# A change to a kernel

A Trainium2 kernel in Tile. Each change is traced through the code before it is run; then its result is given, and at the end why.

## The inputs

From the reference program:

~~~python
D_MODEL = 2048
BATCH = 1
SEQ = 128
DEPTH = 1
DEC_BATCH = 1
DEC_SEQ = 512
PAST_LEN = 128
GRID_W = 64
D_MIX = D_MODEL
D_CONV = D_MIX // 2
D_RNN = D_MIX - D_CONV
D_IN = 2 * D_CONV + 2 * D_RNN
CONV_W = 31
LRU_CONV_W = 4
LRU_BLOCKS = 16
LRU_BLK = D_RNN // LRU_BLOCKS
LRU_C = 8.0
N_KEYS = 128
N_EXPERTS = N_KEYS * N_KEYS
PEER_HEADS = 8
PEER_TOPK = 16
D_KEY = 128
TOKEN_BLOCK = 128
ALPHA = (2.0 * DEPTH) ** 0.25
BETA = (8.0 * DEPTH) ** -0.25
kernel_name = "hymba_conformer_rglru_peer_step"
_first_inputs = setup_inputs
_narrow_inputs = setup_inputs
~~~

The reference program's inputs, by name, type and shape:

~~~text
x_prompt: float32 [1, 128, 2048]
x_sample: float32 [1, 512, 2048]
state_rglru: float32 [1, 1, 2, 1024]
c: float32 [1, 2048]
c_ctx: float32 [2048]
w_ada: float32 [1, 2048, 12288]
b_ada: float32 [1, 12288]
w_in: float32 [1, 2048, 4096]
conv_w: float32 [1, 31, 1024]
conv_b: float32 [1, 1024]
conv_ln_g: float32 [1, 1024]
conv_ln_b: float32 [1, 1024]
lru_conv_w: float32 [1, 4, 1024]
lru_conv_b: float32 [1, 1024]
lru_wa: float32 [1, 2, 16, 64, 64]
lru_ba: float32 [1, 2, 1024]
lru_wx: float32 [1, 2, 16, 64, 64]
lru_bx: float32 [1, 2, 1024]
lru_lam: float32 [1, 2, 1024]
w_out: float32 [1, 2048, 2048]
ln1_g: float32 [1, 2048]
ln1_b: float32 [1, 2048]
w_query: float32 [1, 2048, 2048]
sub_keys: float32 [1, 8, 2, 128, 128]
peer_u: float32 [1, 16384, 2048]
peer_v: float32 [1, 16384, 2048]
ln2_g: float32 [1, 2048]
ln2_b: float32 [1, 2048]
~~~

## The kernel

This version passes the check below. Parts that the changes do not touch are left out, as marked.

~~~python
from contextlib import ExitStack
import concourse.bass as bass
import concourse.tile as tile
from concourse import mybir
from concourse._compat import with_exitstack
F32 = mybir.dt.float32
F32R = mybir.dt.float32r
U32 = mybir.dt.uint32
AF = mybir.ActivationFunctionType
ALU = mybir.AluOpType
AX = mybir.AxisListType
D = 2048
KT = 16
NB_TOK = 256
NA_TOK = 384
NG2 = 64
ND = 512 - NG2
NT = 5
GAP = 143
W = 655
ALPHA = 2.0 ** 0.25
EPS = 1e-6
PSUM = bass.MemoryType.PSUM
DRAM = bass.MemoryType.DRAM
P_CONVW, P_CONVB, P_CLG, P_CLB, P_LCW, P_LCB, P_BA, P_BX, P_LAM, P_H0 = 0, 31, 32, 33, 34, 38, 39, 41, 43, 45
NPAR = 47
@with_exitstack
def layer_kernel(ctx: ExitStack, tc: tile.TileContext, i: dict, y_p: bass.AP, y_s: bass.AP, st_o: bass.AP):
    nc = tc.nc
    V, S, G, T, Q = nc.vector, nc.scalar, nc.gpsimd, nc.tensor, nc.sync
    def pool(stack, name, bufs=1, **kw):
        return stack.enter_context(tc.tile_pool(name=name, bufs=bufs, **kw))
    dram = pool(ctx, "dram", space=DRAM)
    x1_d = dram.tile([NT * 128, D], F32, name="x1_d")
    u2_d = [dram.tile([128, D], F32, name=f"u2_d{t}") for t in range(2)]
    NBLK_T = ND // 32
    g_d = [dram.tile([128, 128, 32], F32, name=f"g_d{b}") for b in range(NBLK_T)]
    mod_d = {s: dram.tile([2, D], F32, name=f"mod_d{s}") for s in (2, 3, 4, 5)}
    const = pool(ctx, "const")
    ident = const.tile([128, 128], F32, name="ident")
    iota = const.tile([128, 128], F32, name="iota")
    Q.dma_start(ident, i["consts"][:, 0:128])
    Q.dma_start(iota, i["consts"][:, 128:256])
    par = const.tile([128, 8, NPAR], F32, name="par")
    Q.dma_start(par, i["par"])
    neghalf = const.tile([128, 1], F32, name="neghalf")
    V.memset(neghalf, -0.5)
    ones = const.tile([128, 128], F32, name="ones")
    V.memset(ones, 1.0 / 1024.0)
    sp4 = const.tile([128, 8, 2], F32, name="sp4")
    sp8n = const.tile([128, 8, 2], F32, name="sp8n")
    hla = pool(ctx, "hla", 2)
    w_p = pool(ctx, "w", 2)
    def split(raw, eng=None):
        n = raw.shape[1:]
        hi = w_p.tile([128, *n], F32R, name="whi", tag="whi")
        lo = w_p.tile([128, *n], F32R, name="wlo", tag="wlo")
        S.copy(hi, raw)
        (eng or V).tensor_tensor(lo, raw, hi.bitcast(F32), op=ALU.subtract)
        return hi, lo
    more = []
    def load_w(src):
        p = w_p
        if more:
            more.append(more.pop(0))
            p = more[0]
        raw = p.tile([128, *src.shape[1:]], F32, name="wraw", tag="wraw", bufs=3)
        Q.dma_start(raw, src)
        return raw
    marks = []
    def mm3(out, ah, al, bh, bl, first, last):
        T.matmul(out, ah, bh, start=first, stop=False)
        T.matmul(out, ah, bl, start=False, stop=False)
        return T.matmul(out, al, bh, start=False, stop=last)
    def ln_stats(p, x):
        n = x.shape[0]
        st = p.tile([128, 4, 6], F32, name="bst", tag="bst", bufs=2)[0:n]
        for q in range(4):
            V.bn_stats(st[:, q, :], x[:, q * 512:(q + 1) * 512])
        mv = p.tile([128, 2], F32, name="bmv", tag="bmv", bufs=2)[0:n]
        V.bn_aggr(mv, st)
        r = p.tile([128, 1], F32, name="rstd", tag="rstd", bufs=3)[0:n]
        V.tensor_scalar(r, mv[:, 1:2], EPS, None, op0=ALU.add)
        G.tensor_tensor(r, r, neghalf[0:n], op=ALU.pow)
        return mv[:, 0:1], r
    es_ps = ExitStack()
    ps_ada = pool(es_ps, "ps_ada", 1, space=PSUM)
    ps_mm = pool(es_ps, "ps_mm", 5, space=PSUM)
    ps_tp = pool(es_ps, "ps_tp", 2, space=PSUM)
    es_hlb = ExitStack()
    hlb = pool(es_hlb, "hlb", 2)
    es_y = ExitStack()
    ybig = pool(es_y, "ybig", 1)
    def tp_bank():
        return ps_tp.tile([128, 512], F32, name="tp", tag="tp")
    def mm_bank():
        return ps_mm.tile([128, 512], F32, name="mm", tag="mm")
    ccs = const.tile([128, KT, 2], F32, name="ccs")
    sT = const.tile([128, KT, 32], F32, name="sT")
    Q.dma_start(ccs, i["cc"])
    V.memset(sT, 0.0)
    sgc = const.tile([128, KT, 2], F32, name="sgc")
    S.activation(sgc, ccs, AF.Sigmoid)
    V.tensor_tensor(sT[:, :, 0:2], sgc, ccs, op=ALU.mult)
    modT = {s: const.tile([128, KT, 2], F32, name=f"modT{s}") for s in (0, 1)}
    def ada_finish(bank, s):
        ba = const.tile([128, 512], F32, name="ba", tag="ba", bufs=1)
        Q.dma_start(ba, i["b_ada"][:, s, :])
        mrow = const.tile([128, 512], F32, name="mrow", tag="mrow", bufs=1)
        V.tensor_tensor(mrow, bank, ba, op=ALU.add)
        if s in (1, 4):
            V.tensor_scalar(mrow, mrow, 1.0, None, op0=ALU.add)
        if s in (0, 1):
            tp = tp_bank()
            for b in range(4):
                T.transpose(tp[:, b * 128:(b + 1) * 128], mrow[:, b * 128:(b + 1) * 128], ident)
            V.tensor_copy(
                modT[s].rearrange("p (j b) g -> p b j g", b=4),
                tp.rearrange("p (b j r) -> p b j r", b=4, j=4)[:, :, :, 0:2],
            )
        else:
            for j in range(4):
                Q.dma_start(mod_d[s][:, j * 512:(j + 1) * 512], mrow[32 * j:32 * j + 2, :])
    w_ada = i["w_ada"]
    def ada_gen(s, p):
        bank = ps_ada.tile([128, 512], F32, name="adab", tag="adab")
        for kt in range(KT):
            was = []
            for h in range(2):
                wa = p.tile([128, 1024], F32, name="wa", tag="wa")
                Q.dma_start(wa, w_ada[kt * 128:(kt + 1) * 128, s * 2048 + h * 1024:s * 2048 + (h + 1) * 1024])
                was.append(wa)
            for j in range(4):
                T.matmul(
                    bank[32 * j:32 * j + 32, :],
                    sT[:, kt, :],
                    was[j // 2][:, (j % 2) * 512:(j % 2 + 1) * 512],
                    start=(kt == 0),
                    stop=(kt == KT - 1),
                    tile_position=(0, 32 * j),
                )
            yield
        ada_finish(bank, s)
        yield
    uhi_b = hlb.tile([128, KT, NB_TOK], F32R, name="uhi_b", tag="hlb")
    ulo_b = hlb.tile([128, KT, NB_TOK], F32R, name="ulo_b", tag="hlb")
    uhi_a = hla.tile([128, KT, ND], F32R, name="uhi_a", tag="hla")
    ulo_a = hla.tile([128, KT, ND], F32R, name="ulo_a", tag="hla")
    with ExitStack() as es:
        adp = pool(es, "ada0", 4)
        xp = pool(es, "xp", 2)
        xnT = ybig.tile([128, KT, 640], F32, name="xnT", tag="ybig")
        for t in range(NT):
            x = xp.tile([128, D], F32, name="x", tag="x")
            if t == 0:
                Q.dma_start(x, i["x_prompt"][0])
            else:
                Q.dma_start(x, i["x_sample"][0, (t - 1) * 128:t * 128])
                for n, c0 in (("er", 0), ("ec", 1024)):
                    e = xp.tile([128, 1024], F32, name="pos", tag="pos", bufs=1)
                    for h in range(2):
                        Q.dma_start(e[h * 64:(h + 1) * 64], i["ec"] if n == "ec" else i["er"][2 * (t - 1) + h:2 * (t - 1) + h + 1].broadcast_to([64, 1024]))
                    V.tensor_tensor(x[:, c0:c0 + 1024], x[:, c0:c0 + 1024], e, op=ALU.add)
            mu, rs = ln_stats(xp, x)
            xn = x
            V.tensor_scalar(xn, x, mu, rs, op0=ALU.subtract, op1=ALU.mult)
            for q in range(4):
                tp = tp_bank()
                for b in range(4):
                    k = 4 * q + b
                    T.transpose(tp[:, b * 128:(b + 1) * 128], xn[:, k * 128:(k + 1) * 128], ident)
                S.copy(xnT[:, 4 * q:4 * q + 4, t * 128:(t + 1) * 128], tp.rearrange("p (b n) -> p b n", b=4))
        for s in (1, 0):
            for _ in ada_gen(s, adp):
                pass
        sc, sh = modT[1], modT[0]
        for k in range(KT):
            V.tensor_scalar(xnT[:, k, 0:128], xnT[:, k, 0:128], sc[:, k, 0:1], sh[:, k, 0:1], op0=ALU.mult, op1=ALU.add)
            V.tensor_scalar(xnT[:, k, 128:640], xnT[:, k, 128:640], sc[:, k, 1:2], sh[:, k, 1:2], op0=ALU.mult, op1=ALU.add)
            S.copy(uhi_b[:, k, :], xnT[:, k, 0:256])
            S.copy(uhi_a[:, k, 0:NA_TOK], xnT[:, k, 256:640])
            V.tensor_tensor(ulo_b[:, k, :], xnT[:, k, 0:256], uhi_b[:, k, :].bitcast(F32), op=ALU.subtract)
            V.tensor_tensor(ulo_a[:, k, 0:NA_TOK], xnT[:, k, 256:640], uhi_a[:, k, 0:NA_TOK].bitcast(F32), op=ALU.subtract)
    def proj(src, mt, hl):
        hi_b, lo_b, hi_a, lo_a = hl
# ... lines 186 to 201 left out
    def gapped(ap, off):
        b = ap[:, off:off + 2 * GAP].rearrange("p (a n) -> p a n", n=GAP)[:, :, 0:128]
        a = ap[:, off + GAP + 128:off + GAP + 512]
        return b, a
    def two(ap):
        return ap.rearrange("p (a n) -> p a n", n=128)
    with ExitStack() as es:
        ada_p = pool(es, "ada1", 2)
        tmp = pool(es, "tmp", 11)
        wgp = pool(es, "wgp", 1)
        ybuf = ybig.tile([128, KT, W], F32, name="ybuf", tag="ybig")
        ns = const.tile([128, 16], F32, name="ns")
        def tt(name):
            return tmp.tile([128, 688], F32, name=name, tag="tmp")
        adas = [g for s in (2, 4, 3, 5) for g in [ada_gen(s, ada_p)]]
        def ada_step(n):
            for _ in range(n):
                while adas:
                    try:
                        next(adas[0])
                        break
                    except StopIteration:
                        adas.pop(0)
        lam = par[:, :, P_LAM:P_LAM + 2]
        sm = [const.tile([128, 8, 2], F32, name=f"sm{n}") for n in range(4)]
        V.tensor_scalar(sm[0], lam, -1.0, None, op0=ALU.mult)
        V.tensor_tensor(sm[1], lam, sm[0], op=ALU.min)
        S.activation(sm[1], sm[1], AF.Exp)
        V.tensor_scalar(sm[2], sm[1], 2.0, None, op0=ALU.add)
        V.reciprocal(sm[2], sm[2])
        V.tensor_tensor(sm[1], sm[1], sm[2], op=ALU.mult)
        V.tensor_tensor(sm[2], sm[1], sm[1], op=ALU.mult)
        V.memset(sm[3], 1.0 / 19.0)
        for n in range(8, -1, -1):
            V.tensor_tensor(sm[3], sm[3], sm[2], op=ALU.mult)
            V.tensor_scalar(sm[3], sm[3], 1.0 / (2 * n + 1), None, op0=ALU.add)
        V.tensor_tensor(sm[3], sm[3], sm[1], op=ALU.mult)
        V.tensor_scalar(sm[0], sm[0], 0.0, 4.0, op0=ALU.max, op1=ALU.mult)
        V.scalar_tensor_tensor(sp4, sm[3], 8.0, sm[0], op0=ALU.mult, op1=ALU.add)
        V.tensor_scalar(sp8n, sp4, -2.0, None, op0=ALU.mult)
        u1 = (uhi_b, ulo_b, uhi_a, ulo_a)
        for c in range(8):
# ... lines 244 to 248 left out
            pb, pa = proj(i["w_in"], c, u1)
            ada_step(3 if c < 4 else 2)
            z = tt("z")
            zb, za = gapped(z, 15)
# ... lines 253 to 257 left out
            co = ybuf[:, c, :]
            V.tensor_scalar(co, z[:, 0:W], par[:, c, 0:1], par[:, c, P_CONVB:P_CONVB + 1], op0=ALU.mult, op1=ALU.add)
            for k in range(1, 31):
                V.scalar_tensor_tensor(co, z[:, k:k + W], par[:, c, k:k + 1], co, op0=ALU.mult, op1=ALU.add)
            if c == 1:
                csum = tt("csum")[:, 0:W]
# ... lines 264 to 267 left out
        def ch_mean(src):
            banks = [tp_bank(), tp_bank()]
            for b, (o, n) in zip(banks, halves):
                T.matmul(b[:, 0:n], ones, src[:, o:o + n], start=True, stop=True)
            return banks
        def conv_norm():
            banks = ch_mean(csum)
            for c in range(8):
                for b, (o, n) in zip(banks, halves):
# ... lines 277 to 318 left out
        def rnn(c):
            xr = xrs.pop(c)
            wg = wgp.tile([128, 4, 128], F32, name="wg", tag="wg")
# ... lines 322 to 332 left out
            for d in range(2):
                th = tt("th")[:, 0:W]
                S.activation(th, gates[2 * d], AF.Tanh, scale=sp4[:, c, d:d + 1])
                ths.append(th)
            for d in range(2):
                S.activation(gates[2 * d], gates[2 * d], AF.Exp, scale=sp8n[:, c, d:d + 1])
            sqs_ = []
            for d in range(2):
                sq = tt("sq")[:, 0:W]
                S.activation(sq, ths[d], AF.Sqrt)
                sqs_.append(sq)
            hs = []
            for d in range(2):
                e0, ix, th, sq = gates[2 * d], gates[2 * d + 1], ths[d], sqs_[d]
                V.tensor_scalar(e0, e0, 0.5, 0.5, op0=ALU.mult, op1=ALU.add)
                V.scalar_tensor_tensor(th, th, 1.0, e0, op0=ALU.add, op1=ALU.mult)
                V.scalar_tensor_tensor(th, th, -2.0, e0, op0=ALU.add, op1=ALU.mult)
                G.tensor_tensor(ix, ix, xr, op=ALU.mult)
                V.tensor_tensor(sq, sq, th, op=ALU.mult)
                V.tensor_scalar(th, th, -2.0, -1.0, op0=ALU.mult, op1=ALU.add)
                V.scalar_tensor_tensor(ix, sq, -2.0, ix, op0=ALU.mult, op1=ALU.mult)
                h0 = par[:, c, P_H0 + d:P_H0 + d + 1]
                if d == 0:
                    V.tensor_tensor_scan(sq[:, 0:128], th[:, 0:128], ix[:, 0:128], 0.0, ALU.mult, ALU.add)
                    V.tensor_tensor_scan(sq[:, GAP:W], th[:, GAP:W], ix[:, GAP:W], h0, ALU.mult, ALU.add)
                    V.tensor_copy(ns[:, c:c + 1], sq[:, 127:128])
                else:
                    V.tensor_tensor_scan(sq[:, 127::-1], th[:, 127::-1], ix[:, 127::-1], 0.0, ALU.mult, ALU.add)
                    V.tensor_tensor_scan(sq[:, W - 1:GAP - 1:-1], th[:, W - 1:GAP - 1:-1], ix[:, W - 1:GAP - 1:-1], h0, ALU.mult, ALU.add)
                    V.tensor_copy(ns[:, 8 + c:9 + c], sq[:, 0:1])
                hs.append(sq)
            for o, n in ((0, 128), (GAP, 512)):
                (V if c == 7 else G).tensor_tensor(hs[0][:, o:o + n], hs[0][:, o:o + n], hs[1][:, o:o + n], op=ALU.add)
            pb, pa = proj(i["w_in"], 16 + c, u1)
            ada_step(2)
# ... lines 368 to 372 left out
            for o, n in ((0, 128), (GAP, 512)):
                V.tensor_tensor(yr[:, o:o + n], hs[0][:, o:o + n], tg[:, o:o + n], op=ALU.mult)
        rnn_in(0)
        for c in range(8):
            if c < 7:
                rnn_in(c + 1)
            rnn(c)
            if c == 0:
                conv_norm()
        ada_step(1000)
        tp = tp_bank()
        T.transpose(tp[0:16, 0:128], ns, ident)
        nso = const.tile([16, 128], F32, name="nso")
        V.tensor_copy(nso, tp[0:16, 0:128])
        Q.dma_start(st_o.rearrange("a b d (c p) -> (a b d c) p", p=128), nso)
        yhi_b = hlb.tile([128, KT, NB_TOK], F32R, name="yhi_b", tag="hlb")
        ylo_b = hlb.tile([128, KT, NB_TOK], F32R, name="ylo_b", tag="hlb")
        yhi_a = hla.tile([128, KT, ND], F32R, name="yhi_a", tag="hla")
        ylo_a = hla.tile([128, KT, ND], F32R, name="ylo_a", tag="hla")
        for k in range(KT):
            yb, ya = (ybuf[:, k, 0:2 * GAP].rearrange("p (a n) -> p a n", n=GAP)[:, :, 0:128], ybuf[:, k, GAP + 128:W])
            S.copy(two(yhi_b[:, k, :]), yb)
            S.copy(yhi_a[:, k, 0:NA_TOK], ya)
            V.tensor_tensor(two(ylo_b[:, k, :]), yb, two(yhi_b[:, k, :].bitcast(F32)), op=ALU.subtract)
            V.tensor_tensor(ylo_a[:, k, 0:NA_TOK], ya, yhi_a[:, k, 0:NA_TOK].bitcast(F32), op=ALU.subtract)
    es_y.close()
    rout = pool(ctx, "rout", 1, side="right")
    ids = rout.tile([128, 2, 128], U32, name="ids")
    gts = rout.tile([128, NT, 128], F32, name="gts")
    ij = rout.tile([128, NT - 1, 2, 128], F32, name="ij")
    es_r = ExitStack()
    rp = pool(es_r, "rp", 1, side="right")
    es_c = ExitStack()
    cp = pool(es_c, "cp", 1, side="right")
    es_cb = ExitStack()
    cpb = pool(es_cb, "cpb", 1, side="right")
    x1 = [(cpb if t < 2 else cp).tile([128, D], F32, name=f"x1_{t}") for t in range(NT)]
    def load_x(t):
        if t == 0:
            Q.dma_start(x1[0], i["x_prompt"][0])
            return
        Q.dma_start(x1[t], i["x_sample"][0, (t - 1) * 128:t * 128])
        for n, c0 in (("er", 0), ("ec", 1024)):
            e = cp.tile([128, 1024], F32, name="bc", tag="bc", bufs=2)
            for h in range(2):
                hs = slice(h * 64, (h + 1) * 64)
                Q.dma_start(e[hs], i["ec"] if n == "ec" else i["er"][2 * (t - 1) + h:2 * (t - 1) + h + 1].broadcast_to([64, 1024]))
            G.tensor_tensor(x1[t][:, c0:c0 + 1024], x1[t][:, c0:c0 + 1024], e, op=ALU.add)
    rr = [0]
    def alt(pattern):
        rr[0] += 1
        return pattern[rr[0] % len(pattern)]
    def w_out(yh, yl, ts, pattern, ngs, rate=0.0):
        for ng in ngs:
            cs = slice(ng * 512, (ng + 1) * 512)
            g1b = {}
            for g in sorted({min(t, 1) for t in ts}):
                g1b[g] = cp.tile([128, 512], F32, name="g1b", tag="g1b", bufs=2)
                Q.dma_start(g1b[g], mod_d[2][g:g + 1, cs].broadcast_to([128, 512]))
            banks = [mm_bank() for _ in ts]
            for kq in range(8):
                raw = load_w(i["w_out"][kq * 256:(kq + 1) * 256, cs].rearrange("(k p) n -> p k n", p=128))
                wh, wl = split(raw, alt(pattern))
                for kk in range(2):
                    k = 2 * kq + kk
                    for n in range(len(ts)):
                        sl = slice(n * 128, (n + 1) * 128)
                        mk = mm3(banks[n], yh[:, k, sl], yl[:, k, sl], wh[:, kk, :], wl[:, kk, :], k == 0, k == KT - 1)
                if rate:
                    marks.append(mk)
                    pace(rate)
            for n, t in enumerate(ts):
                if ng == 0:
                    load_x(t)
                tm = cp.tile([128, 512], F32, name="tm", tag="tm", bufs=1)
                V.tensor_tensor(tm, banks[n], g1b[min(t, 1)], op=ALU.mult)
                V.scalar_tensor_tensor(x1[t][:, cs], x1[t][:, cs], ALPHA, tm, op0=ALU.mult, op1=ALU.add)
    def norm(p, x):
        mu, rs = ln_stats(p, x)
        nm = p.tile([128, 1], F32, name="nm", tag="nm", bufs=2)
        V.tensor_scalar(nm, mu, rs, -1.0, op0=ALU.mult, op1=ALU.mult)
        S.activation(x, x, AF.Identity, scale=rs, bias=nm)
    def affine(x, g, b):
        for h in range(2):
            cs = slice(h * 1024, (h + 1) * 1024)
            gt_ = cp.tile([128, 1024], F32, name="bc", tag="bc", bufs=2)
            Q.dma_start(gt_, g[:, cs].broadcast_to([128, 1024]))
            bt_ = cp.tile([128, 1024], F32, name="bc", tag="bc", bufs=2)
            Q.dma_start(bt_, b[:, cs].broadcast_to([128, 1024]))
            V.tensor_tensor(x[:, cs], x[:, cs], gt_, op=ALU.mult)
            (G if h else V).tensor_tensor(x[:, cs], x[:, cs], bt_, op=ALU.add)
# ... lines 464 to 483 left out
    def top16(vals, idx, src, n):
        V.max(vals[:, 0:8], src)
        V.max_index(idx[:, 0:8], vals[:, 0:8], src)
        s2 = rp.tile([128, 128], F32, name="s2", tag="s2", bufs=1)
        V.match_replace(s2[:, 0:n], vals[:, 0:8], src, -3.0e38)
        V.max(vals[:, 8:16], s2[:, 0:n])
        V.max_index(idx[:, 8:16], vals[:, 8:16], s2[:, 0:n])
    def query(uh, ul, ts, pattern, heads, rate=0.0):
        nt = len(ts)
        N = nt * 128
        o = OFF if ts[0] else 0
        def rt(shape, name, dt=F32, bufs=2):
            return rp.tile([128, *shape], dt, name=name, tag=name, bufs=bufs)
# ... lines 497 to 572 left out
    TB, TA = (0, 1), (2, 3, 4)
    w_out(yhi_b, ylo_b, TB, (V,), range(4))
    u2hi_b = hlb.tile([128, KT, NB_TOK], F32R, name="u2hi_b", tag="hlb")
    u2lo_b = hlb.tile([128, KT, NB_TOK], F32R, name="u2lo_b", tag="hlb")
# ... lines 577 to 581 left out
    u2hi_a = hla.tile([128, KT, ND], F32R, name="u2hi_a", tag="hla")
    u2lo_a = hla.tile([128, KT, ND], F32R, name="u2lo_a", tag="hla")
    OFF = ND - NA_TOK
# ... lines 585 to 590 left out
    gp = pool(ctx, "gp", 1)
    def row_tile(name):
        return gp.tile([128, D], F32, name=name, tag="rows", bufs=2)
    def bcast(src, name, n=128):
        r = row_tile(name)
        Q.dma_start(r[0:n], src.broadcast_to([n, D]))
        return r[0:n]
    def finish(acc, g, out):
        n = acc.shape[0]
        mu, rs = ln_stats(gp, acc)
        V.tensor_scalar(acc, acc, mu, rs, op0=ALU.subtract, op1=ALU.mult)
        V.tensor_tensor(acc, acc, bcast(i["ln2_g"], "lg2", n), op=ALU.mult)
        V.tensor_tensor(acc, acc, bcast(i["ln2_b"], "lb2", n), op=ALU.add)
        Q.dma_start(out, acc)
    def resid(acc, peer, g, row0):
        n = acc.shape[0]
        V.tensor_tensor(acc, peer, bcast(mod_d[5][g:g + 1, :], "g2b", n), op=ALU.mult)
        x1t = row_tile("x1t")
        Q.dma_start(x1t[0:n], x1_d[row0:row0 + n, :])
        V.scalar_tensor_tensor(acc, x1t[0:n], ALPHA, acc, op0=ALU.mult, op1=ALU.add)
    NBLK = 16
    def gather_gen():
        def gather(src, idx):
            r = row_tile("rows")
            d = G.indirect_dma_start(out=r, out_offset=None, in_=src, in_offset=bass.IndirectOffsetOnAxis(ap=idx, axis=0))
            if len(marks) > LAG:
                tc.add_manual_dep(d.ins, marks[-1 - LAG].ins.name,
                                  mybir.DependencyInfo(mybir.DependencyClass.Sync, mybir.DependencyReason.DATA), reason="pace")
            return r
        ctxs = {}
        def setup(t):
            u = gp.tile([128, D], F32, name="urow", tag="urow", bufs=1)
            acc = gp.tile([128, D], F32, name="gacc", tag="gacc", bufs=1)
            coef = gp.tile([128, 128], F32, name="coef", tag="coef", bufs=2)
            dots = gp.tile([128, 128], F32, name="dots", tag="dots", bufs=2)
# ... lines 626 to 628 left out
            else:
                id2 = gp.tile([128, 64], U32, name="id2", bufs=1)
                gt2 = gp.tile([128, 64], F32, name="gt2", bufs=1)
# ... lines 632 to 636 left out
                idx, gt_ = id2, gt2
            return u, acc, coef, dots, idx, gt_
        def ustep(t, p):
            if t not in ctxs:
                ctxs[t] = setup(t)
            u, _, coef, dots, idx, gt_ = ctxs[t]
            r = gather(i["peer_u"], idx[:, p:p + 1])
            V.scalar_tensor_tensor(r, r, 1.0, u, op0=ALU.mult, op1=ALU.mult, accum_out=dots[:, p:p + 1])
            if p % NBLK == NBLK - 1:
                sl = slice(p + 1 - NBLK, p + 1)
                S.activation(coef[:, sl], dots[:, sl], AF.Gelu_apprx_tanh)
                V.tensor_tensor(coef[:, sl], coef[:, sl], gt_[:, sl], op=ALU.mult)
        def vstep(t, p):
            _, acc, coef, _, idx, _ = ctxs[t]
            r = gather(i["peer_v"], idx[:, p:p + 1])
            if p == 0:
                V.tensor_scalar(acc, r, coef[:, 0:1], None, op0=ALU.mult)
            else:
                V.scalar_tensor_tensor(acc, r, coef[:, p:p + 1], acc, op0=ALU.mult, op1=ALU.add)
            if t == 0 and p == 127:
                resid(acc, acc, 0, 0)
                finish(acc, 0, y_p[0])
            if t == 1 and p == 63:
                up = row_tile("up")
                Q.dma_start(up[0:NG2], acc[NG2:2 * NG2])
                acc = acc[0:NG2]
                V.tensor_tensor(acc, acc, up[0:NG2], op=ALU.add)
                resid(acc, acc, 1, 128)
                finish(acc, 1, y_s[0, 0:NG2])
        seq = [(0, p) for p in range(128)] + [(1, p) for p in range(64)]
        for n in range(len(seq) + NBLK):
            if n < len(seq):
                ustep(*seq[n])
                yield
            if n >= NBLK:
                vstep(*seq[n - NBLK])
                yield
    R_OUT, R_Q, R_A, R_V, R_SV = 0.8, 0.5, 0.8, 0.6, 0.75
    gg = gather_gen()
    LAG = 2
    due = [0.0]
    def pace(n):
        due[0] += n
        while due[0] >= 1.0:
            due[0] -= 1.0
            next(gg, None)
    query(u2hi_a, u2lo_a, TA, (G,), range(8), R_Q)
    es_r.close()
    es_ps.close()
    NS = 48
    ahead = []
    gep = pool(ctx, "gep", 2)
    ps_s = pool(ctx, "ps_s", 2, space=PSUM)
    def s_half(sps, e, half, rate):
        raw = load_w(i["peer_uT"][e, :, half * 8:half * 8 + 8, :])
        wh, wl = split(raw, G)
        for kk in range(8):
            k = half * 8 + kk
            T.matmul(sps, wh[:, kk, :], u2hi_a[:, k, :], start=(k == 0), stop=False)
            T.matmul(sps, wh[:, kk, :], u2lo_a[:, k, :], start=False, stop=False)
            mk = T.matmul(sps, wl[:, kk, :], u2hi_a[:, k, :], start=False, stop=(k == KT - 1))
        marks.append(mk)
        pace(rate)
    def s_stage(e, rate):
        sps = ps_s.tile([128, ND], F32, name="sps", tag="sps")
        for half in range(2):
            s_half(sps, e, half, rate)
            yield None
        ge = gep.tile([128, ND], F32, name="ge", tag="ge")
        S.activation(ge, sps, AF.Gelu_apprx_tanh)
        yield ge
    def ahead_gen():
        for e in range(NS):
            for ge in s_stage(e, R_A):
                if ge is None:
                    yield
            d_ = dram.tile([128, ND], F32, name=f"ge_d{e}")
            Q.dma_start(d_, ge)
            ahead.append(d_)
    ag = ahead_gen()
    with ExitStack() as es:
        sp_ = pool(es, "gst", 2)
        ps_t = pool(es, "ps_t", 1, space=PSUM)
        ps_g = pool(es, "ps_g", 4, space=PSUM)
        for blk in range(NBLK_T):
            td, n0 = divmod(blk * 32 + OFF, 128)
            if n0 == 0 or blk == 0:
                tp = ps_t.tile([128, 512], F32, name="tpg", tag="tpg")
                T.transpose(tp[:, 0:128], ij[:, td, 0, :], ident)
                T.transpose(tp[:, 128:256], ij[:, td, 1, :], ident)
                T.transpose(tp[:, 256:384], gts[:, td + 1, :], ident)
                ijgT = sp_.tile([128, 3, 128], F32, name="ijgT", tag="ijgT")
                S.copy(ijgT, tp[:, 0:384].rearrange("p (a n) -> p a n", a=3))
                nij = sp_.tile([128, 2, 128], F32, name="nij", tag="nij")
                V.tensor_scalar(nij[:, 0], ijgT[:, 0], -1.0, None, op0=ALU.mult)
                V.tensor_scalar(nij[:, 1], ijgT[:, 2], -1.0, None, op0=ALU.mult)
            st = sp_.tile([128, 128, 32], F32, name="gst", tag="gst")
            for t4 in range(8):
                bank = ps_g.tile([128, 4, 128], F32, name="gps", tag="gps")
                for tt_ in range(4):
                    n = n0 + t4 * 4 + tt_
                    A = sp_.tile([128, 128], F32, name="A", tag="A", bufs=6)
                    B = sp_.tile([128, 128], F32, name="B", tag="B", bufs=6)
                    if n % 3:
                        S.activation(A, iota, AF.Abs, bias=nij[:, 0, n:n + 1])
                        S.activation(A, A, AF.Relu, scale=nij[:, 1, n:n + 1], bias=ijgT[:, 2, n:n + 1])
                    else:
                        V.tensor_scalar(A, iota, ijgT[:, 0, n:n + 1], ijgT[:, 2, n:n + 1], op0=ALU.is_equal, op1=ALU.mult)
                    V.tensor_scalar(B, iota, ijgT[:, 1, n:n + 1], None, op0=ALU.is_equal)
                    T.matmul(bank[:, tt_, :], B, A, start=True, stop=True)
                S.copy(st[:, :, t4 * 4:t4 * 4 + 4], bank.rearrange("p t i -> p i t"))
                next(ag, None)
            Q.dma_start(g_d[blk], st)
        for _ in ag:
            pass
    with ExitStack() as es:
        dp = pool(es, "dp", 1)
        ps_v = pool(es, "ps_v", 4, space=PSUM)
        vaccT = dp.tile([128, KT, ND], F32, name="vaccT")
        CI = 8
        for q in range(128 // CI):
            wt = []
            for ii in range(CI):
                e = q * CI + ii
                if ii % 4 == 0:
                    gt = dp.tile([128, 4, NBLK_T, 32], F32, name="gt", tag="gt", bufs=1)
                    for b in range(NBLK_T):
                        Q.dma_start(gt[:, :, b, :], g_d[b][:, e:e + 4, :])
                if e < NS:
                    ge = gep.tile([128, ND], F32, name="ge", tag="ge")
                    Q.dma_start(ge, ahead[e])
                else:
                    ge = list(s_stage(e, R_SV))[-1]
                V.tensor_tensor(ge, ge, gt[:, ii % 4].rearrange("p b t -> p (b t)"), op=ALU.mult)
                eh = dp.tile([128, ND], F32R, name="eh", tag="eh", bufs=CI + 1)
                el = dp.tile([128, ND], F32R, name="el", tag="el", bufs=CI + 1)
                S.copy(eh, ge)
                V.tensor_tensor(el, ge, eh.bitcast(F32), op=ALU.subtract)
                wt.append((eh, el))
            for cb in range(8):
                cs = slice(cb * 256, (cb + 1) * 256)
                banks = [ps_v.tile([128, 512], F32, name="vps", tag="vps") for _ in range(2)]
                for i4 in range(CI // 4):
                    e = q * CI + 4 * i4
                    raw = load_w(i["peer_v"][e * 128:(e + 4) * 128, cs].rearrange("(i p) n -> p i n", p=128))
                    vh, vl = split(raw, G)
                    for x in range(4):
                        ii = 4 * i4 + x
                        eh, el = wt[ii]
                        for d2 in range(2):
                            ds_ = slice(d2 * 128, (d2 + 1) * 128)
                            mk = mm3(banks[d2][:, 0:ND], vh[:, x, ds_], vl[:, x, ds_], eh, el, ii == 0, ii == CI - 1)
                    marks.append(mk)
                    pace(R_V if e < NS else R_SV)
                for d2 in range(2):
                    if q == 0:
                        S.copy(vaccT[:, 2 * cb + d2, :], banks[d2][:, 0:ND])
                    else:
                        V.tensor_tensor(vaccT[:, 2 * cb + d2, :], vaccT[:, 2 * cb + d2, :], banks[d2][:, 0:ND], op=ALU.add)
        pace(10000)
        CW = 112
        for c in range(ND // CW):
            acc = gp.tile([128, D], F32, name="facc", tag=("gacc", "urow")[c % 2])[0:CW]
            for k4 in range(4):
                bank = ps_v.tile([128, 512], F32, name="vps", tag="vps")
                for b in range(4):
                    T.transpose(bank[0:CW, b * 128:(b + 1) * 128], vaccT[:, 4 * k4 + b, c * CW:(c + 1) * CW], ident)
                S.copy(acc[:, k4 * 512:(k4 + 1) * 512], bank[0:CW, :])
            resid(acc, acc, 1, 128 + NG2 + c * CW)
            finish(acc, 1, y_s[0, NG2 + c * CW:NG2 + (c + 1) * CW])
def _arrays(inp):
    import numpy as np
    a = {}
    f = lambda k: np.asarray(inp[k])
    a["x_prompt"], a["x_sample"] = f("x_prompt"), f("x_sample")
    a["cc"] = np.stack([f("c_ctx").reshape(KT, 128), f("c").reshape(KT, 128)], -1).transpose(1, 0, 2)
    a["w_ada"] = f("w_ada")[0]
    ba = f("b_ada").reshape(6, 4, 512)
    bp = np.zeros((4, 32, 6, 512), np.float32)
    for g in range(2):
        bp[:, g] = ba.transpose(1, 0, 2)
    a["b_ada"] = bp.reshape(128, 6, 512)
    a["w_in"] = f("w_in")[0].reshape(KT, 128, 32, 128).transpose(2, 1, 0, 3)
    a["w_out"] = f("w_out")[0]
    a["w_query"] = f("w_query")[0].reshape(KT, 128, 16, 128).transpose(2, 1, 0, 3)
    a["keysT"] = f("sub_keys")[0].reshape(16, 128, 128).transpose(2, 0, 1)
    rows = [f("conv_w")[0], f("conv_b"), f("conv_ln_g"), f("conv_ln_b"), f("lru_conv_w")[0], f("lru_conv_b"),
            f("lru_ba")[0], f("lru_bx")[0], f("lru_lam")[0], f("state_rglru").reshape(2, 1024)]
    a["par"] = np.concatenate(rows, 0).reshape(NPAR, 8, 128).transpose(2, 1, 0)
    wg = np.zeros((2, 64, 8, 2, 2, 2, 64), np.float32)
    for m, k in enumerate(("lru_wa", "lru_wx")):
        w = f(k)[0].reshape(2, 8, 2, 64, 64)
        for b in range(2):
            wg[b, :, :, :, m, b, :] = w[:, :, b].transpose(2, 1, 0, 3)
    a["wg"] = wg.reshape(128, 8, 4, 128)
    a["peer_u"], a["peer_v"] = f("peer_u")[0], f("peer_v")[0]
    a["peer_uT"] = a["peer_u"].reshape(128, 128, KT, 128).transpose(0, 3, 2, 1)
    for k in ("ln1_g", "ln1_b", "ln2_g", "ln2_b"):
        a[k] = f(k)
    om = (1.0 / (10000.0 ** (np.arange(512, dtype=np.float32) / np.float32(512)))).astype(np.float32)
    for k, n in (("er", 8), ("ec", 64)):
        p = np.arange(n, dtype=np.float32)[:, None] * om
        a[k] = np.concatenate([np.sin(p), np.cos(p)], -1).astype(np.float32)
    a["consts"] = np.concatenate([np.eye(128, dtype=np.float32), np.tile(np.arange(128, dtype=np.float32), (128, 1))], 1)
    return {k: np.ascontiguousarray(v) for k, v in a.items()}
_OUTS = {"y_prompt": (1, 128, 2048), "y_sample": (1, 512, 2048), "new_state": (1, 1, 2, 1024)}
def _program(arrays):
    import concourse.bacc as _bacc
    nc = _bacc.Bacc("TRN2", target_bir_lowering=False, num_devices=1)
    aps = {k: nc.dram_tensor("in_" + k, a.shape, mybir.dt.from_np(a.dtype), kind="ExternalInput").ap() for k, a in arrays.items()}
    outs = [nc.dram_tensor(k, s, F32, kind="ExternalOutput").ap() for k, s in _OUTS.items()]
    with tile.TileContext(nc) as tc:
        layer_kernel(tc, aps, *outs)
    return nc
def kernel(**inputs):
    from concourse.bass_utils import run_bass_kernel_spmd as _run
    arrays = _arrays(inputs)
    nc = _program(arrays)
    r = _run(nc, [{"in_" + k: a for k, a in arrays.items()}], core_ids=[0])
    return tuple(r.results[0][k] for k in _OUTS)
~~~

## The check

Each version is built for the chip and then run in the instruction-level simulator with its race detector on. The run must end, and the outputs must be finite and agree with the reference within bounds. A version can fail by a data race, a semaphore race, a deadlock, NaN or inf, wrong values, a read of memory that it has not written, or a refusal by the build. The simulator fills memory that was never written with NaN and refuses most reads of bytes that still belong to an earlier tile. Tile gives a tile its slot at its first write; tiles of one tag take their slots in the order in which the code first writes them, while other ready work may be reordered; a deadlock over slots is found when the kernel is built.

## Change 1, to the kernel above

~~~diff
--- before.py
+++ after.py
@@ -41,14 +41,16 @@
     iota = const.tile([128, 128], F32, name="iota")
     Q.dma_start(ident, i["consts"][:, 0:128])
     Q.dma_start(iota, i["consts"][:, 128:256])
-    par = const.tile([128, 8, NPAR], F32, name="par")
+    es_k = ExitStack()
+    kc = pool(es_k, "kc", side="right")
+    par = kc.tile([128, 8, NPAR], F32, name="par")
     Q.dma_start(par, i["par"])
     neghalf = const.tile([128, 1], F32, name="neghalf")
     V.memset(neghalf, -0.5)
-    ones = const.tile([128, 128], F32, name="ones")
+    ones = kc.tile([128, 128], F32, name="ones")
     V.memset(ones, 1.0 / 1024.0)
-    sp4 = const.tile([128, 8, 2], F32, name="sp4")
-    sp8n = const.tile([128, 8, 2], F32, name="sp8n")
+    sp4 = kc.tile([128, 8, 2], F32, name="sp4")
+    sp8n = kc.tile([128, 8, 2], F32, name="sp8n")
     hla = pool(ctx, "hla", 2)
     w_p = pool(ctx, "w", 2)
     def split(raw, eng=None):
@@ -95,18 +97,18 @@
         return ps_tp.tile([128, 512], F32, name="tp", tag="tp")
     def mm_bank():
         return ps_mm.tile([128, 512], F32, name="mm", tag="mm")
-    ccs = const.tile([128, KT, 2], F32, name="ccs")
-    sT = const.tile([128, KT, 32], F32, name="sT")
+    ccs = kc.tile([128, KT, 2], F32, name="ccs")
+    sT = kc.tile([128, KT, 32], F32, name="sT")
     Q.dma_start(ccs, i["cc"])
     V.memset(sT, 0.0)
-    sgc = const.tile([128, KT, 2], F32, name="sgc")
+    sgc = kc.tile([128, KT, 2], F32, name="sgc")
     S.activation(sgc, ccs, AF.Sigmoid)
     V.tensor_tensor(sT[:, :, 0:2], sgc, ccs, op=ALU.mult)
-    modT = {s: const.tile([128, KT, 2], F32, name=f"modT{s}") for s in (0, 1)}
+    modT = {s: kc.tile([128, KT, 2], F32, name=f"modT{s}") for s in (0, 1)}
     def ada_finish(bank, s):
-        ba = const.tile([128, 512], F32, name="ba", tag="ba", bufs=1)
+        ba = kc.tile([128, 512], F32, name="ba", tag="ba", bufs=1)
         Q.dma_start(ba, i["b_ada"][:, s, :])
-        mrow = const.tile([128, 512], F32, name="mrow", tag="mrow", bufs=1)
+        mrow = kc.tile([128, 512], F32, name="mrow", tag="mrow", bufs=1)
         V.tensor_tensor(mrow, bank, ba, op=ALU.add)
         if s in (1, 4):
             V.tensor_scalar(mrow, mrow, 1.0, None, op0=ALU.add)
@@ -210,7 +212,7 @@
         tmp = pool(es, "tmp", 11)
         wgp = pool(es, "wgp", 1)
         ybuf = ybig.tile([128, KT, W], F32, name="ybuf", tag="ybig")
-        ns = const.tile([128, 16], F32, name="ns")
+        ns = kc.tile([128, 16], F32, name="ns")
         def tt(name):
             return tmp.tile([128, 688], F32, name=name, tag="tmp")
         adas = [g for s in (2, 4, 3, 5) for g in [ada_gen(s, ada_p)]]
@@ -223,7 +225,7 @@
                     except StopIteration:
                         adas.pop(0)
         lam = par[:, :, P_LAM:P_LAM + 2]
-        sm = [const.tile([128, 8, 2], F32, name=f"sm{n}") for n in range(4)]
+        sm = [kc.tile([128, 8, 2], F32, name=f"sm{n}") for n in range(4)]
         V.tensor_scalar(sm[0], lam, -1.0, None, op0=ALU.mult)
         V.tensor_tensor(sm[1], lam, sm[0], op=ALU.min)
         S.activation(sm[1], sm[1], AF.Exp)
@@ -382,7 +384,7 @@
         ada_step(1000)
         tp = tp_bank()
         T.transpose(tp[0:16, 0:128], ns, ident)
-        nso = const.tile([16, 128], F32, name="nso")
+        nso = kc.tile([16, 128], F32, name="nso")
         V.tensor_copy(nso, tp[0:16, 0:128])
         Q.dma_start(st_o.rearrange("a b d (c p) -> (a b d c) p", p=128), nso)
         yhi_b = hlb.tile([128, KT, NB_TOK], F32R, name="yhi_b", tag="hlb")
@@ -396,6 +398,7 @@
             V.tensor_tensor(two(ylo_b[:, k, :]), yb, two(yhi_b[:, k, :].bitcast(F32)), op=ALU.subtract)
             V.tensor_tensor(ylo_a[:, k, 0:NA_TOK], ya, yhi_a[:, k, 0:NA_TOK].bitcast(F32), op=ALU.subtract)
     es_y.close()
+    es_k.close()
     rout = pool(ctx, "rout", 1, side="right")
     ids = rout.tile([128, 2, 128], U32, name="ids")
     gts = rout.tile([128, NT, 128], F32, name="gts")
@@ -683,7 +686,7 @@
     query(u2hi_a, u2lo_a, TA, (G,), range(8), R_Q)
     es_r.close()
     es_ps.close()
-    NS = 48
+    NS = 60
     ahead = []
     gep = pool(ctx, "gep", 2)
     ps_s = pool(ctx, "ps_s", 2, space=PSUM)
@@ -698,7 +701,7 @@
         marks.append(mk)
         pace(rate)
     def s_stage(e, rate):
-        sps = ps_s.tile([128, ND], F32, name="sps", tag="sps")
+        sps = ps_s.tile([128, 512], F32, name="sps", tag="sps")[:, 0:ND]
         for half in range(2):
             s_half(sps, e, half, rate)
             yield None
@@ -753,57 +756,111 @@
         dp = pool(es, "dp", 1)
         ps_v = pool(es, "ps_v", 4, space=PSUM)
         vaccT = dp.tile([128, KT, ND], F32, name="vaccT")
-        CI = 8
-        for q in range(128 // CI):
-            wt = []
-            for ii in range(CI):
-                e = q * CI + ii
-                if ii % 4 == 0:
-                    gt = dp.tile([128, 4, NBLK_T, 32], F32, name="gt", tag="gt", bufs=1)
-                    for b in range(NBLK_T):
-                        Q.dma_start(gt[:, :, b, :], g_d[b][:, e:e + 4, :])
-                if e < NS:
-                    ge = gep.tile([128, ND], F32, name="ge", tag="ge")
-                    Q.dma_start(ge, ahead[e])
-                else:
-                    ge = list(s_stage(e, R_SV))[-1]
-                V.tensor_tensor(ge, ge, gt[:, ii % 4].rearrange("p b t -> p (b t)"), op=ALU.mult)
-                eh = dp.tile([128, ND], F32R, name="eh", tag="eh", bufs=CI + 1)
-                el = dp.tile([128, ND], F32R, name="el", tag="el", bufs=CI + 1)
-                S.copy(eh, ge)
-                V.tensor_tensor(el, ge, eh.bitcast(F32), op=ALU.subtract)
-                wt.append((eh, el))
+        chunks = [(e, 4) for e in range(0, NS, 4)]
+        while chunks[-1][0] + chunks[-1][1] < 128:
+            e = chunks[-1][0] + chunks[-1][1]
+            chunks.append((e, 4 if (128 - e) % 8 else 8))
+        gts_ = {}
+        def gt_gen():
+            for g in range(32):
+                gts_[g] = dp.tile([128, 4, NBLK_T, 32], F32, name="gt", tag="gt", bufs=2)
+                for b in range(NBLK_T):
+                    Q.dma_start(gts_[g][:, :, b, :], g_d[b][:, 4 * g:4 * g + 4, :])
+                    yield g
+        gtg = gt_gen()
+        wts = {}
+        def prep(e):
+            if e < NS:
+                ge = gep.tile([128, ND], F32, name="ge", tag="ge")
+                Q.dma_start(ge, ahead[e])
+            else:
+                ge = list(s_stage(e, R_SV))[-1]
+            V.tensor_tensor(ge, ge, gts_[e // 4][:, e % 4].rearrange("p b t -> p (b t)"), op=ALU.mult)
+            eh = dp.tile([128, ND], F32R, name="eh", tag="eh", bufs=9)
+            el = dp.tile([128, ND], F32R, name="el", tag="el", bufs=9)
+            S.copy(eh, ge)
+            V.tensor_tensor(el, ge, eh.bitcast(F32), op=ALU.subtract)
+            wts[e] = (eh, el)
+        gpos = [0]
+        def gt_step(n, lim):
+            for _ in range(n):
+                if gpos[0] < lim * NBLK_T:
+                    gpos[0] += 1
+                    next(gtg)
+        gt_step(2 * NBLK_T, 2)
+        for q, (e0, ce) in enumerate(chunks):
+            for e in range(e0, e0 + ce):
+                if e not in wts:
+                    prep(e)
+            last = e0 + ce == 128
+            if last:
+                pace(10000)
+                CW, NC = 112, ND // 112
+                f0 = hla.tile([128, KT, ND], F32, name="f0", tag="hla").rearrange("p a b -> p (a b)")
+                f1 = hla.tile([128, KT, ND], F32, name="f1", tag="hla").rearrange("p a b -> p (a b)")
+                accs = (f0[0:CW, 0:3 * D].rearrange("p (c n) -> p c n", c=3), f1[0:CW, 0:D].rearrange("p (c n) -> p c n", c=1))
+                lg2, lb2 = f1[0:CW, D:2 * D], f1[0:CW, 2 * D:3 * D]
+                g2b = gp.tile([128, D], F32, name="g2b", tag="urow", bufs=1)[0:CW]
+                Q.dma_start(g2b, mod_d[5][1:2, :].broadcast_to([CW, D]))
+                Q.dma_start(lg2, i["ln2_g"].broadcast_to([CW, D]))
+                Q.dma_start(lb2, i["ln2_b"].broadcast_to([CW, D]))
+                bst = gp.tile([128, NC, 8, 6], F32, name="bstf")[0:CW]
             for cb in range(8):
                 cs = slice(cb * 256, (cb + 1) * 256)
                 banks = [ps_v.tile([128, 512], F32, name="vps", tag="vps") for _ in range(2)]
-                for i4 in range(CI // 4):
-                    e = q * CI + 4 * i4
+                if last and cb % 2 == 0:
+                    x1t = row_tile("x1t")[0:CW].rearrange("p (c n) -> p c n", c=NC)
+                    Q.dma_start(x1t, x1_d[128 + NG2:NT * 128, cb * 256:cb * 256 + 512].rearrange("(c p) n -> p c n", p=CW))
+                for i4 in range(ce // 4):
+                    e = e0 + 4 * i4
                     raw = load_w(i["peer_v"][e * 128:(e + 4) * 128, cs].rearrange("(i p) n -> p i n", p=128))
                     vh, vl = split(raw, G)
                     for x in range(4):
-                        ii = 4 * i4 + x
-                        eh, el = wt[ii]
+                        eh, el = wts[e + x]
+                        f, l = i4 + x == 0, e + x == e0 + ce - 1
                         for d2 in range(2):
                             ds_ = slice(d2 * 128, (d2 + 1) * 128)
-                            mk = mm3(banks[d2][:, 0:ND], vh[:, x, ds_], vl[:, x, ds_], eh, el, ii == 0, ii == CI - 1)
+                            mk = mm3(banks[d2][:, 0:ND], vh[:, x, ds_], vl[:, x, ds_], eh, el, f, l)
                     marks.append(mk)
                     pace(R_V if e < NS else R_SV)
+                    gt_step(2, min(32, (e0 + ce) // 4 + (2 if e0 + ce >= NS else 1)))
                 for d2 in range(2):
                     if q == 0:
                         S.copy(vaccT[:, 2 * cb + d2, :], banks[d2][:, 0:ND])
                     else:
                         V.tensor_tensor(vaccT[:, 2 * cb + d2, :], vaccT[:, 2 * cb + d2, :], banks[d2][:, 0:ND], op=ALU.add)
-        pace(10000)
-        CW = 112
-        for c in range(ND // CW):
-            acc = gp.tile([128, D], F32, name="facc", tag=("gacc", "urow")[c % 2])[0:CW]
-            for k4 in range(4):
-                bank = ps_v.tile([128, 512], F32, name="vps", tag="vps")
-                for b in range(4):
-                    T.transpose(bank[0:CW, b * 128:(b + 1) * 128], vaccT[:, 4 * k4 + b, c * CW:(c + 1) * CW], ident)
-                S.copy(acc[:, k4 * 512:(k4 + 1) * 512], bank[0:CW, :])
-            resid(acc, acc, 1, 128 + NG2 + c * CW)
-            finish(acc, 1, y_s[0, NG2 + c * CW:NG2 + (c + 1) * CW])
+                if not last:
+                    if cb % 2 and e0 + 4 + cb // 2 < NS:
+                        prep(e0 + 4 + cb // 2)
+                    continue
+                for d2 in range(2):
+                    dt = 2 * cb + d2
+                    bank = ps_s.tile([128, 512], F32, name="fps", tag="sps")
+                    for c in range(NC):
+                        T.transpose(bank[0:CW, c * 128:(c + 1) * 128], vaccT[:, dt, c * CW:(c + 1) * CW], ident)
+                    bv = bank[0:CW].rearrange("p (c n) -> p c n", c=NC)
+                    for a, c0, c1 in ((accs[0], 0, 3), (accs[1], 3, 4)):
+                        V.tensor_tensor(a[:, :, dt * 128:(dt + 1) * 128], bv[:, c0:c1],
+                                        g2b[:, dt * 128:(dt + 1) * 128].unsqueeze(1).to_broadcast([CW, c1 - c0, 128]), op=ALU.mult)
+                for a, c0, c1 in ((accs[0], 0, 3), (accs[1], 3, 4)):
+                    V.scalar_tensor_tensor(a[:, :, cs], x1t[:, c0:c1, (cb % 2) * 256:(cb % 2 + 1) * 256], ALPHA, a[:, :, cs], op0=ALU.mult, op1=ALU.add)
+                    for c in range(c0, c1):
+                        V.bn_stats(bst[:, c, cb, :], a[:, c - c0, cs])
+        for c in range(NC):
+            acc = accs[c // 3][:, c % 3, :]
+            mv = gp.tile([128, 2], F32, name="bmv", tag="bmv", bufs=2)[0:CW]
+            V.bn_aggr(mv, bst[:, c])
+            r = gp.tile([128, 1], F32, name="rstd", tag="rstd", bufs=3)[0:CW]
+            V.tensor_scalar(r, mv[:, 1:2], EPS, None, op0=ALU.add)
+            G.tensor_tensor(r, r, neghalf[0:CW], op=ALU.pow)
+            nm = gp.tile([128, 1], F32, name="nmf", bufs=2)[0:CW]
+            V.tensor_scalar(nm, mv[:, 0:1], r, -1.0, op0=ALU.mult, op1=ALU.mult)
+            for h in range(2):
+                hs = slice(h * 1024, (h + 1) * 1024)
+                S.activation(acc[:, hs], acc[:, hs], AF.Identity, scale=r, bias=nm)
+                V.tensor_tensor(acc[:, hs], acc[:, hs], lg2[:, hs], op=ALU.mult)
+                (G if h else V).tensor_tensor(acc[:, hs], acc[:, hs], lb2[:, hs], op=ALU.add)
+                Q.dma_start(y_s[0, NG2 + c * CW:NG2 + (c + 1) * CW, hs], acc[:, hs])
 def _arrays(inp):
     import numpy as np
     a = {}
~~~

### Trace

1. The diff, hunk by hunk.
 - `es_k`/`kc`: a right-side SBUF pool takes `par`, `ones`, `sp4`, `sp8n`, `ccs`, `sT`, `sgc`, `modT`, `ba`, `mrow`, `ns`, `sm`, `nso`. It closes after `es_y.close()`.
 - `NS`: 48 to 60, so there are more `ge_d{e}` DRAM tiles.
 - `sps`: now a [128, 512] tile sliced to ND, tag "sps".
 - Last phase: the fixed `CI = 8` loop becomes `chunks`. The gt loads become `gt_gen`/`gt_step` (tag "gt", bufs 2). `prep(e)` fills `wts` (tags "eh"/"el", bufs 9).
 - Tail: the output transposes and the norm's `bn_stats` move into the last chunk, with the rest of the norm after the chunk loop, using `f0`/`f1` in tag "hla", `g2b` in "urow", `x1t` in "rows", `bstf`, `nmf`, and the "sps" banks.

2. `kc` lifetime. The later users of `par`, `ones`, `sp4`, `sp8n` printed are the `lam`/`sp4`/`sp8n` setup, `conv_norm` (through `ch_mean`), `rnn` and the conv loop, all before `es_y.close()`. `ada_step(1000)` drains the ada generators, so `ba`, `mrow` and `sT` have their last use before `es_k.close()`. `nso` is written and stored before it as well. `kc` is the first right-side pool and is closed before `rout` opens, so the stack order holds. `ident`, `iota` and `neghalf`, used late, stay in `const`. Left-out lines might touch `par`, and nothing printed after the close does.

3. `NS = 60`. `ahead_gen` yields twice per expert block, plus the drain `for _ in ag`. So `ahead` has 60 entries, and `prep` reads `ahead[e]` only for `e < NS`. The index range holds.

4. Constants and chunks. ND = 512 - 64 = 448 and NBLK_T = 448 // 32 = 14. The first list gives e0 = 0, 4, ..., 56, fifteen chunks of 4. Then e = 60: 68 % 8 = 4, so (60, 4). Then e = 64: 64 % 8 = 0, so (64, 8), and so on to (120, 8). The total is 128, and `last` is met once, at (120, 8).

5. PSUM. `ps_s` has 2 banks and `ps_v` has 4, out of 8. [128, 512] F32 is exactly one 2 KiB bank. In the tail `bank[0:CW, c*128:(c+1)*128]` with c up to 3 ends at column 512, inside that bank. Transposes do not accumulate, so sharing a bank among four of them is safe as the Trainium skill's PSUM page describes.

6. SBUF growth in the last phase. One more "gt" slot is 4 * 14 * 32 * 4 = 7168 bytes, and `bstf` is 4 * 8 * 6 * 4 = 768. Against that, `kc` gives back par 1504, ones 512, sT 2048, ba 2048, mrow 2048, nso 512 and several small tiles, about 9.6 KB. "eh"/"el" stay at 9 slots each. Peak use does not grow here.

7. Tile lifetimes of "eh"/"el". In a chunk of 4 below NS, four entries are live while four more are prepared for the next chunk: 8 of 9 slots. In a chunk of 8 starting at 64, eight are prepared at the top; the chunk before it has finished its reads in code order. A ninth slot remains, and there is no cycle.

8. The gt schedule: who writes `gts_[g]` before `prep` reads it? Each `next(gtg)` issues one DMA, `gts_[g][:, :, b, :]`, for one b of 14. `prep(e)` reads `gts_[e // 4][:, e % 4]` over all 14 values of b. Before the loop, `gt_step(2 * NBLK_T, 2)` runs 28 times, so groups 0 and 1 are complete and `gpos` is 28.

9. Chunk (0, 4). `prep(0)` to `prep(3)` read group 0, complete. In the cb loop, the limit is (0 + 4) // 4 + 1 = 2, because 4 >= 60 is false. `gpos[0] < 28` is false, so nothing is issued. At cb = 1, 3, 5, 7, `prep(4)` to `prep(7)` read group 1, complete. This trip is sound.

10. Chunk (4, 4). Experts 4 to 7 are in `wts`. The limit is 8 // 4 + 1 = 3, so group 2 may be loaded, 2 DMAs per call, and with ce = 4 there is one i4 trip per cb. At cb = 0 the DMAs are b = 0, 1 (`gpos` 30). At cb = 1 they are b = 2, 3 (`gpos` 32). Then `if cb % 2 and e0 + 4 + cb // 2 < NS` holds with 4 + 4 + 0 = 8, and `prep(8)` is called.

11. `prep(8)` executes `V.tensor_tensor(ge, ge, gts_[e // 4][:, e % 4].rearrange("p b t -> p (b t)"), op=ALU.mult)` with group 2. `gts_[2]` exists, so there is no KeyError, but only b = 0 to 3 of its 14 blocks have a write in the code. Columns 128 to 447 of the operand have no writer ahead of this read. Is there another writer, such as an earlier larger step? `gt_step` is called only before the loop and once per i4, and `gtg` is advanced nowhere else. The remaining DMAs for b = 4 to 13 come at cb = 2 to 6, after the read. Tile derives dependences from code order, so those DMAs wait for this read rather than feed it.

12. What the bytes hold. Tag "gt" has two slots, and group 2 takes the one group 0 had. The unwritten part holds group 0's blocks, which belong to an earlier tile. `prep(9)` at cb = 3 would see b = 0 to 7 only, and `prep(10)` at cb = 5 b = 0 to 11. `prep(11)` at cb = 7 sees all 14. The pattern repeats in a middle chunk such as (28, 4): the limit is 9 and `prep(32)` again sees 4 blocks of group 8.

13. Beyond NS. At chunk (56, 4), e0 + ce = 60 gives limit 17. Entering it, `gpos` is 15 * 14 = 210 (groups 0 to 14), so its 16 steps complete group 15 and start group 16. Chunk (60, 4) prepares group 15 at its top, complete, and its 16 steps carry `gpos` from 226 to 242, past group 16's end at 238, into group 17. Chunk (64, 8) then prepares experts 68 to 71 from group 17 at its top with only 4 of 14 blocks written (252 would be needed). This is a second shortfall of the same kind, later.

14. Tail, briefly. `f0`/`f1` take "hla" slots after the last `s_stage(127)`, which is prepared at the top of chunk (120, 8). f0 uses 6144 of 7168 columns, as does f1. `x1t` is 4 * 512 = 2048 columns, one row tile. `pace(10000)` finishes the gathers before `g2b` takes "urow". The vector multiply has one PSUM input, as that engine allows. No fault is found there.

15. Weighing. The read in `prep(8)` is fixed by code order on every schedule, and none of the printed lines supplies the missing ten blocks. It comes before the step 13 shortfall. The simulator refuses most reads of bytes still belonging to an earlier tile, so the stop is expected there rather than as wrong values later. No space, bank or deadlock fault precedes it. The forecast is a read of memory not written for this tile.

Verdict before the run: it reads memory that it has not written, or goes out of bounds (chance of passing: 4 in 100).

### Result

The version read memory that it had not written, or went out of bounds.

~~~text
RuntimeError: Attempt to read data for sbuf tensor gt_19237 (id: 3059) accessed memory that's potentially conflicting with
  - gt_18822 (line 766, id: 3001)
~~~

## Trying a fix

Steps 10 to 12 found this: `gt_19237` (id 3059) is likely group 2, read by `prep(8)`, and `gt_18822` (id 3001) group 0, its slot's earlier tile. The limit must stay two groups past each chunk; one offset also mends step 13's shortfall.

~~~diff
--- before.py
+++ after.py
@@ -824,5 +824,5 @@
                     marks.append(mk)
                     pace(R_V if e < NS else R_SV)
-                    gt_step(2, min(32, (e0 + ce) // 4 + (2 if e0 + ce >= NS else 1)))
+                    gt_step(2, min(32, (e0 + ce) // 4 + 2))
                 for d2 in range(2):
                     if q == 0:
~~~

Chunk (0, 4) now loads group 2, and each chunk of 4 issues the 14 DMAs of one further group within its 16 steps. Chunks (56, 4) and (60, 4) complete groups 16 and 17 before (64, 8); chunks of 8 issue 28 within 32. Each new group takes a slot whose readers stand earlier in the code, so two slots suffice. The remaining risk is the tail, which the first stop may have hidden. Chance of passing: 87 in 100.

The patched version passed the check.

The pass confirms that two groups of lead end the refused reads; it was not run on a chip. This cures the fault and keeps the loads spread over the trips. Advancing `gtg` to the end of group `e // 4` before each `prep` should also do (not run), but would issue the rest of a group at once. The ids fit "likely group 2", if they count SBUF tiles: the printed code makes 53 from group 0 to group 2 without the gathers, and nine calls of `pace` at 0.6 add about five, which gives the 58 between the two ids. "chunks of 8 issue 28" fails for (120, 8), which issues none.

## Why change 1 failed

The deciding rule, from the check's text, is that most reads of bytes still belonging to an earlier tile are refused. Before the change, all `NBLK_T` DMAs of a `gt` tile stood in the code ahead of its first multiply, so each read was covered. By the code, a chip would multiply by stale gates and give wrong values (not run).

The trace in hindsight. The forecast was right, by the real cause. Steps 10 and 11 decided it; their counts (4 of 14 blocks, columns 128 to 447) recount correctly. Step 13's second shortfall is real: `gpos` 242 against 252. The patched version does not have it, since chunk (60, 4) ends at 252. Its pass also shows no fault of space, slots or the tail in the simulator, nor one from the left-out lines that step 2 names.

To carry over. When a one-shot load is turned into a generator advanced a few DMAs per loop trip, count the steps issued before the first read of each tile, including the limit argument, and compare with the blocks that the read covers.
